# A change to a kernel

A Trainium2 kernel in raw Bass. Each change is traced through the code before it is run; then its result is given, and at the end why.

## The inputs

From the reference program:

~~~python
D_MODEL = 1024
BATCH = 1
SEQ = 256
DEPTH = 2
GRID_W = 64
CTX_LEN = 256
HEAD_DIM = 64
EPS = 1e-6
NEG = -1e30
FOURIER_WIDTH = D_MODEL // 2
FOURIER_GROUPS = 4
FOURIER_GROUP_CH = FOURIER_WIDTH // FOURIER_GROUPS
WIN_Q_HEADS = (D_MODEL // 2) // HEAD_DIM
WIN_KV_HEADS = 2
WIN_RADIUS = 128
WIN_BLOCK = 128
EV_IN_WIDTH = FOURIER_WIDTH + (WIN_Q_HEADS + 2 * WIN_KV_HEADS) * HEAD_DIM
EV_OUT_WIDTH = FOURIER_WIDTH + WIN_Q_HEADS * HEAD_DIM
NA_HEADS = D_MODEL // HEAD_DIM
NA_KH = 8
NA_KW = 16
ROPE_THETA = 10000.0
ROPE_FREQS = HEAD_DIM // 4
D_FF = ((8 * D_MODEL // 3 + 255) // 256) * 256
N_EVEN = (DEPTH + 1) // 2
N_ODD = DEPTH // 2
DEPTH_2 = 1
N_META = 16
D_HY = 512
HY_GROUPS = 8
HY_SHORT = 3
HY_EMB = 33
HY_BANDS = (HY_EMB - 1) // 2
HY_FFN = 64
HY_TARGET = 1e-2
HY_DECAY_HI = 0.3
HY_DECAY_LO = 1.5
D_RG = 1024
RG_HEADS = 8
RG_HEAD_DIM = D_RG // RG_HEADS
RG_CONV = 4
RG_C = 8.0
PEER_HEADS = 8
N_KEYS = 128
N_EXPERTS = N_KEYS * N_KEYS
D_KEY = 256
def setup_inputs(seed=0):
    out = dict(first_inputs(seed))
    for name, value in second_inputs(seed + 1).items():
        if name != "x":
            out[name + "_2"] = value
    return out
def setup_inputs(seed=0):
    import zlib
    import numpy as np
    out = dict(_drawn_inputs(seed))
    spreads = {}
    factors = {'norm1_g': 5.924,
     'norm2_g': 3.662,
     'ev_q_norm': 8.0,
     'ev_k_norm': 8.0,
     'ev_sink': 8.0,
     'od_q_norm': 8.0,
     'od_k_norm': 8.0,
     'od_rel_bias': 8.0,
     'g_final_2': 24.985,
     'b_gate_2': 54.832,
     'hy_freq_2': 37.477,
     'rg_gate_b_2': 200.0,
     'g_ffn_2': 200.0,
     'meta_2': 8.0,
     'g_mix_2': 8.0,
     'hy_conv_b_2': 8.0,
     'hy_w1_2': 2.699,
     'hy_b1_2': 2.699,
     'hy_w2_2': 2.814,
     'hy_b2_2': 3.702,
     'hy_w3_2': 2.704,
     'hy_b3_2': 3.581,
     'rg_conv_b_2': 64.0,
     'rg_gate_w_2': 18.192,
     'rg_lambda_2': 60.672}
    for name, (base, spread) in spreads.items():
        noise = np.random.default_rng([zlib.crc32(name.encode()), seed]).standard_normal(out[name].shape)
        drawn = base * np.exp(spread * noise) if base else spread * noise
        out[name] = __import__('jax').numpy.asarray(drawn.astype(out[name].dtype))
    for name, factor in factors.items():
        out[name] = (out[name] * factor).astype(out[name].dtype)
    return out
~~~

## The kernel

This version passes the check below. Parts that the changes do not touch are left out, as marked.

~~~python
from contextlib import ExitStack
import numpy as np
import concourse.bass as bass
from concourse import mybir
F32 = mybir.dt.float32
F32R = mybir.dt.float32r
U32 = mybir.dt.uint32
ALU = mybir.AluOpType
ACT = mybir.ActivationFunctionType
AX = mybir.AxisListType.X
P = 128
D = 1024
DC = D // P
L = 256
C = 256
T = L + C
QT = L // P
FF = 2816
FC = FF // P
HD = 64
EPS = 1e-6
NEG = -1e30
META = 16
LT = META + L
HY = 512
HC = HY // P
RC = 8
EMB = 33
HF = 64
FQ = 384
TTW = [128, 128, LT - 256]
KEYS = 128
# ... lines 33 to 38 stand in the diff
RING = 6
PARTS = 3
LB = 3
LOWEST = -3.0e38
OWN1 = 3
OWNP = 5
CONDW = 42
GROUP = 2
STREAM = [("ada0a", 16), ("ev_in", 10), ("ada0b", 32), ("ada1a", 16), ("ev_out", 8), ("ffn_gu0", 2 * FC), ("ffn_d0", FC),
          ("od_in", 24), ("ada1b", 32), ("od_out", 8), ("ffn_gu1", 2 * FC), ("ffn_d1", FC),
          ("w_in2a", 16), ("rg_gate0", 2), ("w_in2b", 12), ("w_in2c", 6), ("rg_gate1", 2), ("w_in2d", 10), ("rg_out", 8),
          ("hy_out", 4), ("w_out2", 8), ("wq", 16), ("peer0", AHEAD), ("peerx", EXTRA),
          ("peer", 2 * KEYS - DONE)]
SLOT = {}
_at = 0
for _n, _c in STREAM:
    SLOT[_n] = _at
    _at += _c
NSLOTS = _at
SPLIT = ("ev_in", "ev_out", "ffn_gu0", "ffn_d0", "od_in", "ffn_gu1", "ffn_d1", "w_in2a", "w_in2b", "w_in2c", "w_in2d",
         "wq", "peer0", "peer")
ORD = {}
KIND = []
_n = [0, 0]
for _name, _c in STREAM:
    _k = _name in SPLIT
    ORD[_name] = _n[_k]
    for _i in range(_c):
        KIND.append((_k, _n[_k], _name, _i))
        _n[_k] += 1
HALF = RING // 2
_base = SLOT["peerx"]
KEEP = [(_base + HALF + _i) % RING for _i in range(HALF)]
# ... lines 72 to 81 stand in the diff
    LAST.append(_held[_r][-1] if _r in _held else None)
    _held.setdefault(_r, []).append(_s)
    LOADS.append(len(_held[_r]))
TILES = [("ev_in", 10), ("ev_out", 8), ("ffn_gu0", 2 * FC), ("ffn_d0", 8), ("od_in", 16), ("od_out", 8),
         ("ffn_gu1", 2 * FC), ("ffn_d1", 8), ("w_in2a", 16), ("rg_gate0", 16), ("w_in2b", 12),
         ("w_in2c", 6), ("rg_gate1", 16), ("w_in2d", 10), ("rg_out", 8), ("hy_out", 8), ("w_out2", 8), ("wq", 16), ("peer0", AHEAD)]
TILE = {}
_at = 0
for _n, _c in TILES:
    TILE[_n] = _at
    _at += _c
PARAMS = [("c", 16), ("ada_b", 96), ("n1g", 16), ("n2g", 16), ("gmix", 8), ("gffn", 8), ("qkg", 4),
          ("sink", 8), ("hcw", 36), ("hcb", 12), ("hskip", 4), ("rcw", 64), ("rcb", 16), ("rgb", 32),
          ("rlam", 16), ("bgate", 16), ("hyb", 4)]
MIX = [(_n, _j) for _n in ("w_in2a", "w_in2b", "w_in2c", "w_in2d") for _j in range(dict(TILES)[_n])]
PAR = {}
_at = 0
for _n, _c in PARAMS:
    PAR[_n] = _at
    _at += _c
NPAR = _at
X0 = 0
H0 = 4096
P0 = 12288
SQ0 = 20480
# ... lines 107 to 124 left out
XC0, RG0, IG0, TG0, HFW0 = (14144 + 2176 * _i for _i in range(5))
# ... lines 126 to 172 left out
def extra_until(q):
    return 0 if q < 0 else min(EXTRA * DC, DC + (EXTRA - 1) * DC * (q + 1) // EXTRA_HALVES)
# ... lines 175 to 180 left out
ROUNDS = (KEYS - 2 - DONE) // 3
def up_block(e):
    return 2 * (e - 1) - DONE
def spread_block(e):
    return min(2 * e + 3, KEYS + e) - DONE
def build(nc, t, out):
    with ExitStack() as ctx:
        small_zone = ctx.enter_context(nc.sbuf_tensor("small_zone", [P, NSMALL], F32))
        ring = ctx.enter_context(nc.sbuf_tensor("weight_ring", [P, RING * 1024], F32))
# ... lines 190 to 221 left out
        w_parts = ctx.enter_context(nc.sbuf_tensor("w_parts", [P, PARTS * 2 * 1024], F32R))
# ... lines 223 to 234 left out
        wp = [w_parts[:, r * 2048:(r + 1) * 2048].rearrange("p (h n) -> p h n", h=2) for r in range(PARTS)]
        ap_ = a_parts[:, :].rearrange("p (r h n) -> p r h n", r=3, h=2)
        twins = [ctx.enter_context(nc.psum_tensor(f"banks{2 * i}", [P, 1024], F32)) for i in range(4)]
        bank = [twins[i // 2][:, i % 2 * 512:(i % 2 + 1) * 512] for i in range(8)]
# ... lines 239 to 259 left out
        kept = [ring[:, r * 1024 + j * L:r * 1024 + (j + 1) * L] for r in KEEP for j in range(1024 // L)]
# ... lines 261 to 265 left out
        landed = [sem(f"weights_landed{r}") for r in range(RING)]
# ... lines 267 to 366 left out
        gate_psum = sem("expert_gates_summed")
        gate_copied = sem("expert_gates_copied")
        extra_ready = sem("extra_expert_products_ready")
        extra_gelu = sem("extra_expert_gelu_ready")
        extra_gated = sem("extra_expert_activations_gated")
        fin_hi = sem("input_high_parts")
        seeded = sem("residual_in_sum")
# ... lines 374 to 377 left out
        gate_kept = sem("later_gates_copied")
# ... lines 379 to 387 left out
        ea_ready = sem("expert_activations_ready")
        ev_used = sem("expert_activations_used")
# ... lines 390 to 431 left out
        mask_e = view(MASKE0, QT, T)
        bias = [[view(BIAS0 + (2 * qt + g) * 8 * L, 8, L) for g in range(2)] for qt in range(QT)]
        mask_o = view(MASKO0, QT, L)
        stat = view(ST0, 4, 2 * UNITS)
        QKN = [5, 16]
        CHUNKS = [[(4 + j, T, j // 4, SQ0 + j * T, R0 + j * T) for j in range(5)],
                  [(j, [L, T][j // 8], 2 + j // 8, SQ10 + j % 2 * T, R10 + j % 2 * T) for j in range(16)]]
        def keys_of(l, qt):
            return T if l == 1 or qt < QT else C
        def pairs(l):
            return [(pair, qt) for pair in range(ATT[l]["pairs"]) for qt in range(ATT[l]["qt"])]
        def head(half):
            return slice(64 * half, 64 * half + 64)
        def evacuated(eng, name, count):
            eng.wait_ge(tile_free, TILE[name] + count)
        VBANKS = [[3, 6, 7, 2], [0, 1, 3, 6]]
        def down_blocks(m):
            return min(FC, (FC * (m + 1) - 1) // 8 + 3)
        block = ctx.enter_context(nc.Block())
        @block.sync
        def _(sp):
            def load(s):
                sp.dma_start(slot(s), t["stream"][s, :, :]).then_inc(landed[PLACE[s]], 16)
            for s in range(RING):
                load(s)
# ... lines 457 to 464 stand in the diff
                    return extra_ready, i + 1
                if name in ("ada0a", "ada1a") and KIND[last + 1][0]:
                    return ada_rows, 1 + (name == "ada1a")
                if KIND[last + 1][0]:
                    return tile_free, TILE[name] + dict(TILES)[name]
                return blocks_used, n + 2
            s = RING
            while s < NSLOTS:
                sem_, v = release(s)
                run = 1
                while (s + run < NSLOTS and release(s + run) == (sem_, v + run)
                       and PLACE[s + run] == (PLACE[s] + run) % RING and LAST[s + run] == s + run - RING):
                    run += 1
                if run < 2 * RING or LAST[s] != s - RING:
                    sp.wait_ge(sem_, v)
                    load(s)
                    s += 1
                    continue
                with sp.Fori(0, run // RING) as i:
                    for j in range(RING):
                        sp.wait_ge(sem_, i * RING + (v + j))
                        src = t["stream"][bass.ds(i * RING + (s + j), 1), :, :].rearrange("a p n -> p (a n)")
                        sp.dma_start(slot(s + j), src).then_inc(landed[PLACE[s + j]], 16)
                s += run // RING * RING
# ... lines 489 to 493 left out
        def _(pe):
            def weights(s, i=None):
                v = 16 * LOADS[s]
                pe.wait_ge(landed[PLACE[s]], v if i is None else i * 16 + v)
                return slot(s).rearrange("p (k m) -> p k m", k=8)
            def bank_of(n, i=None):
                if n >= LB:
                    pe.wait_ge(tile_free, n - LB + 1 if i is None else i * RING + (n - LB + 1))
                return bank[n % LB]
            def project(name, count, rhs, w, start=0, until=None, normed_by=None):
                s0, n0 = SLOT[name], TILE[name]
                def tile(j, i=None):
                    wb = weights(s0 + j, i)
                    o = bank_of(n0 + j, i)
                    for k in range(DC):
                        if j == 0 and normed_by is not None:
# ... lines 510 to 518 left out
                rounds = count // RING
                if rounds >= 2:
                    with pe.Fori(0, rounds) as i:
                        for j in range(RING):
                            tile(j, i)
                    rest = range(rounds * RING, count)
# ... lines 525 to 528 left out
            def packed(name, tiles, chunks, rhs, w):
                for m in range(tiles):
                    o = bank_of(TILE[name] + m)
                    for k in range(chunks):
                        b = m * chunks + k
                        if b % 8 == 0:
                            wb = weights(SLOT[name] + b // 8)
# ... lines 536 to 539 left out
            def ada(phase, name, b, row, first, last):
                wb = weights(SLOT[name] + b).rearrange("p k m -> p (k m)")
# ... lines 542 to 586 left out
            def project_and_sum(name, rhs, w, k, phase=None):
                for m in range(DC):
                    project(name, DC, rhs, w, m, m + 1)
                    if m == 0 and phase is not None:
# ... lines 591 to 717 left out
            def split_block(n, i=None, parts=None):
                pe.wait_ge(w_lo, n + 1 if i is None else i * RING + (n + 1))
                return (fwp if parts is None else parts)[n % PARTS].rearrange("p h (k m) -> p h k m", k=DC)
            def split_tile(name, j, w, i=None, k_norm=None):
                wb = split_block(ORD[name] + j, i)
                o = bank_of(TILE[name] + j, i)
                for k in range(DC):
                    if k_norm is not None:
# ... lines 726 to 745 left out
            def gate_up(l, w):
                name = f"ffn_gu{l}"
                rounds = 2 * FC // RING
                split_first(name, w, 2 * l + 1)
                for j in range(2, RING):
                    split_tile(name, j, w)
                with pe.Fori(1, rounds) as i:
                    for j in range(RING):
                        split_tile(name, j, w, i)
                for j in range(rounds * RING, 2 * FC):
# ... lines 756 to 830 left out
            def rg_gates(d):
                pe.wait_ge(xc_ready, d + 1)
                name = f"rg_gate{d}"
                for m in range(16):
                    o = bank_of(TILE[name] + m)
                    if m % 8 == 0:
                        wb = weights(SLOT[name] + m // 8)
# ... lines 838 to 975 left out
            for e in range(AHEAD):
                query_tile("peer0", e)
            evacuated(pe, "peer0", AHEAD)
# ... lines 979 to 981 left out
                    mm = pe.transpose(bank[n][:, tt * P:(tt + 1) * P], view(at, QT, P)[:, tt, :], ident)
                mm.then_inc(picks_t, 1)
            pe.wait_ge(picks_copied, 3)
            one1, one2 = view(OH10, 16, P), second_rows[:, :].rearrange("p (j n) -> p j n", j=16)
            def extra_step(n):
                x, k = divmod(n, DC)
                wb = weights(SLOT["peerx"] + x) if k == 0 else slot(SLOT["peerx"] + x).rearrange("p (k m) -> p k m", k=8)
                if k == 0 and x >= 2:
                    pe.wait_ge(extra_gelu, x - 1)
                mm = pe.matmul(bank[5 + x % 2][:, 0:L], wb[:, k, :], N2[:, k, :], start=(k == 0), stop=(k == DC - 1))
                if k == DC - 1:
                    mm.then_inc(extra_ready, 1)
            def gate_tokens(q):
                h = q % 2
                pe.wait_ge(oh1, (q + 1) * OWN1)
                pe.wait_ge(oh2, q + 1)
                if q >= 2:
                    pe.wait_ge(gate_copied, q - 1)
                for j in range(8):
                    if j == OWN1:
                        pe.wait_ge(oh1_act, q + 1)
                    if j == OWNP:
                        pe.wait_ge(oh1_pool, q + 1)
                    mm = pe.matmul(twins[h][:, j * P:(j + 1) * P], one1[:, 8 * h + j, :], one2[:, 8 * h + j, :],
# ... lines 1006 to 1023 stand in the diff
                pe.wait_ge(w_lo, B + b + 1 if i is None else i * RING + (B + b + 1))
                w = wp[(B + b) % PARTS].rearrange("p h (k m) -> p h k m", k=DC)
                o = bank[e % 3]
                def high_product(k):
                    return pe.matmul(o[:, :], w[:, 0, k, :], n2p[:, :, k, :], start=(k == 0), stop=(k == DC - 1))
                def low_product(k):
                    return pe.matmul(o[:, 0:L], w[:, 1, k, :], n2p[:, 0, k, :], start=False, stop=False)
                high_product(0).then_inc(parts_begun, 1)
                low_product(0)
                for k in range(1, DC):
                    low_product(k)
                    mm = high_product(k)
                mm.then_inc(eu_ready, 1)
            def spread(e, b, i=None, last=False):
                pe.wait_ge(ea_ready, e + 1 if i is None else i * 3 + (e + 1))
                pe.wait_ge(w_lo, B + b + 1 if i is None else i * RING + (B + b + 1))
                for n in range(4):
                    for m, (ha, hw) in enumerate(TERMS):
                        mm = pe.matmul(acc[n][:, :], ap_[:, e % 3, ha, (n // 2) * P:(n // 2 + 1) * P],
                                       wp[(B + b) % PARTS][:, hw, (n % 2) * 512:(n % 2 + 1) * 512], start=False,
                                       stop=(last and m == 2), skip_group_check=True)
                        if n == 0 and m == 0:
                            mm.then_inc(parts_begun, 1)
                    if last:
                        mm.then_inc(acc_ready, 1)
                if not last:
# ... lines 1050 to 1055 stand in the diff
                up(e + 2, up_block(e + 2))
                spread(e, spread_block(e))
            with pe.Fori(1, ROUNDS) as i:
                for e in range(DONE, DONE + 3):
                    up(e + 2, up_block(e + 2), i)
                    spread(e, spread_block(e), i)
            for e in range(DONE + 3 * ROUNDS, KEYS):
                if e + 2 < KEYS:
                    up(e + 2, up_block(e + 2))
                spread(e, spread_block(e), last=(e == KEYS - 1))
        @block.scalar
        def _(act):
            links = [0]
            def link(ins):
                links[0] += 1
                ins.then_inc(act_chain, 1)
                act.wait_ge(act_chain, links[0])
            def square(k, c):
                if c == DC - 1:
                    act.activation(stat[:, 3, 0:1], ones[:, 0:1], ACT.Sqrt)
                evacuated(act, BEFORE[k], c + 1)
                if k == 4:
                    act.activation(norms[4]["sq"][:, c, META:LT], HR[:, c, META:LT] if c >= 3 else X[:, c, 0:L],
                                   ACT.Square).then_inc(squares_ready, 1)
                    return
# ... lines 1081 to 1086 left out
            def norm(k):
# ... lines 1088 to 1094 left out
                if k == 2:
                    high("od_in", PARTS - 1, begun=False)
                if k == 4:
                    high_mix(1)
                if k == 0:
                    ada_copy(0)
                    for b in range(PARTS - 1):
                        high("ev_in", b)
# ... lines 1103 to 1120 left out
            def project_in(l, name, j, first):
                if l == 0 and j == 0:
                    high(name, PARTS - 1)
# ... lines 1124 to 1131 left out
                if j + PARTS < dict(STREAM)[name]:
                    high(name, j + PARTS)
# ... lines 1134 to 1150 left out
            def attention(l):
                u0 = l * PAIRS
                us = pairs(l)
                for i in range(PAIRS + 2):
                    if l == 0 and i == PAIRS:
                        for b in range(PARTS - 1):
                            high("ev_out", b, None, owp)
# ... lines 1158 to 1173 left out
            def high(name, b, i=None, parts=None, begun=True):
                s, n = SLOT[name] + b, ORD[name] + b
                v = 16 * LOADS[s]
                act.wait_ge(landed[PLACE[s]], v if i is None else i * 16 + v)
                if n >= PARTS and begun:
                    act.wait_ge(parts_begun, n - PARTS + 2 if i is None else i * RING + (n - PARTS + 2))
                parts = fwp if parts is None else parts
                act.activation(parts[n % PARTS][:, 0, :], slot(s), ACT.Copy).then_inc(w_hi, 1)
            def high_mix(b):
                high(*MIX[b], None, mwp)
            def ffn(l, w):
                name = f"ffn_gu{l}"
                for m in range(FC):
# ... lines 1187 to 1190 left out
                    for b in (2 * m + 3, 2 * m + 4):
                        if b < 2 * FC:
                            high(name, b)
                        else:
                            high(f"ffn_d{l}", b - 2 * FC)
                done = PARTS
                for m in range(DC):
                    until = down_blocks(m)
                    for b in range(done, until):
                        high(f"ffn_d{l}", b)
                    done = until
                    if l == 0:
                        if m == DC - 1:
                            for b in range(PARTS - 1):
                                high("od_in", b)
# ... lines 1206 to 1213 left out
            def before_ffn(l):
                for c in range(DC):
                    if l == 0 and c + PARTS - 1 < DC:
                        high("ev_out", c + PARTS - 1, None, owp)
                    if c == DC - 1:
                        for b in range(PARTS - 1):
                            high(f"ffn_gu{l}", b)
                        high(f"ffn_gu{l}", PARTS - 1, begun=False)
# ... lines 1222 to 1255 left out
            for j in range(14, 16):
                high("od_in", j + 5)
                qk_root(1, j)
            high("od_in", 21)
            v_rows_out(0)
            for b in (22, 23):
                high("od_in", b)
# ... lines 1263 to 1348 left out
            for c in range(DC):
                if c == DC - 1:
                    for b in range(PARTS - 1):
                        high("wq", b, None, query_parts["wq"])
                square(5, c)
            norm(5)
            high("wq", PARTS - 1, None, query_parts["wq"])
# ... lines 1356 to 1363 left out
            for j in range(16):
# ... lines 1365 to 1368 left out
                if j < 15:
                    high(name, b, None, query_parts[name])
# ... lines 1371 to 1373 left out
            high("peer0", PARTS - 1, None, query_parts["peer0"])
            gates = view(0, KEYS, L)
            for e in range(AHEAD):
                if e == AHEAD - 2:
# ... lines 1378 to 1381 left out
                act.activation(gates[:, e, :], b[:, 0:L], ACT.Gelu_apprx_tanh).then_inc(tile_free, 1)
                if e + PARTS < AHEAD:
                    high("peer0", e + PARTS, None, query_parts["peer0"])
# ... lines 1385 to 1387 left out
            act.wait_ge(picks_copied, 3)
            for src, at in ((E1T0, NE1T0), (GT0, NGT0)):
                act.activation(view(at, L), view(src, L), ACT.Copy, scale=-1.0).then_inc(negated, 1)
            act.wait_ge(negated, 2)
            one1 = view(OH10, 16, P)
            later = view(AHEAD * L, L, KEYS - AHEAD)
            gt, ne1, ngt = view(GT0, L), view(NE1T0, L), view(NGT0, L)
            def first_rows(q):
                if q >= 2:
                    act.wait_ge(gate_psum, q - 1)
                rows = one1[:, 8 * (q % 2) + OWN1:8 * (q % 2) + OWNP, :]
                for m in range(OWNP - OWN1):
                    j = 8 * q + OWN1 + m
                    last = act.activation(rows[:, m, :], iota, ACT.Square, bias=ne1[:, j:j + 1])
                last.then_inc(key_distance, 1)
                act.wait_ge(key_distance, q + 1)
                for m in range(OWNP - OWN1):
                    j = 8 * q + OWN1 + m
                    last = act.activation(rows[:, m, :], rows[:, m, :], ACT.Relu, bias=gt[:, j:j + 1], scale=ngt[:, j:j + 1])
                last.then_inc(oh1_act, 1)
            def gates_out(q):
                act.wait_ge(gate_psum, q + 1)
                act.activation(later[:, 8 * q:8 * q + 8, :],
                               twins[q % 2][:, :].rearrange("p (t e) -> p t e", t=8)[:, :, AHEAD:], ACT.Copy).then_inc(gate_kept, 1)
            def extra(x):
# ... lines 1413 to 1419 stand in the diff
                    first_rows(q)
# ... lines 1421 to 1428 stand in the diff
                act.activation(view(HALF0 + e % 3 * L, L), bank[e % 3][:, L:2 * L], ACT.Copy).then_inc(half_copied, 1)
            def gelu(e, i=None):
                n = e + 1 - DONE
# ... lines 1432 to 1439 stand in the diff
            for e in range(DONE, DONE + 3):
                high("peer", up_block(e + 2), None, wp)
                copy_half(e + 1)
                high("peer", spread_block(e), None, wp)
                gelu(e + 1)
            with act.Fori(1, ROUNDS) as i:
                for e in range(DONE, DONE + 3):
                    high("peer", up_block(e + 2), i, wp)
                    copy_half(e + 1, i)
                    high("peer", spread_block(e), i, wp)
                    gelu(e + 1, i)
            for e in range(DONE + 3 * ROUNDS, KEYS):
                if e + 2 < KEYS:
                    high("peer", up_block(e + 2), None, wp)
                if e + 1 < KEYS:
                    copy_half(e + 1)
                high("peer", spread_block(e), None, wp)
                if e + 1 < KEYS:
                    gelu(e + 1)
            act.activation(stat[:, 3, 0:1], ones[:, 0:1], ACT.Sqrt)
            def final_root(tt):
                act.wait_ge(yvar_ready, tt + 1)
                act.activation(stat[:, 1, tt:tt + 1], stat[:, 1, tt:tt + 1], ACT.Sqrt, bias=small("eps"),
                               scale=1.0 / D).then_inc(ystd_ready, 1)
            for n in range(4):
# ... lines 1465 to 1469 left out
        def _(dve):
# ... lines 1471 to 1475 left out
            def ts(o, a, s1, s2, op0, op1=None):
                if op1 is None:
# ... lines 1478 to 1658 left out
            def low(name, b, i=None, parts=None):
                s, n = SLOT[name] + b, ORD[name] + b
                dve.wait_ge(w_hi, n + 1 if i is None else i * RING + (n + 1))
                parts = fwp if parts is None else parts
# ... lines 1663 to 1969 left out
                    dve.tensor_copy(pair_rows(CHF, tt, g), pair_rows(CH, tt, g))
                    last = dve.tensor_copy(pair_rows(CLF, tt, g), pair_rows(CL, tt, g))
                link(last)
                for half, (rank, dst) in enumerate(((CHF0, E1F0), (CLF0, E2F0))):
                    span = slice(2 * g * TOPK, 2 * (g + 1) * TOPK)
                    link(tt_(EQ, view(rank, QT, P)[:, :, span].unsqueeze(3).broadcast_to([P, QT, 2 * TOPK, TOPK]),
                             ranks.unsqueeze(1).unsqueeze(1).broadcast_to([P, QT, 2 * TOPK, TOPK]), ALU.is_equal))
                    for tt in range(QT):
                        e = EQ[:, tt].rearrange("p (j n) k -> p j n k", j=2)
                        key = TIh[:, tt * PH + 2 * g:tt * PH + 2 * g + 2, half, :]
                        last = tt_(e, e, key.unsqueeze(2).broadcast_to([P, 2, TOPK, TOPK]), ALU.mult)
                    link(last)
                    link(dve.tensor_reduce(view(dst, QT, P)[:, :, span], EQ, AX, ALU.add))
            dve.wait_ge(cs_exp, 1)
            GS = view(GM0, NP)
            link(dve.tensor_reduce(GS, GV, AX, ALU.add))
            link(dve.reciprocal(GS, GS))
            tt_(GV, GV, GS.unsqueeze(2).broadcast_to([P, NP, TOPK]), ALU.mult).then_inc(picks_ready, 1)
            dve.wait_ge(picks_copied, 3)
            dve.wait_ge(ks_copied, 8)
            keys = bank[4][:, 0:P]
            dve.tensor_copy(keys, iota).then_inc(psum_iota, 1)
            dve.wait_ge(psum_iota, 1)
            one1, one2 = view(OH10, 16, P), second_rows[:, :].rearrange("p (j n) -> p j n", j=16)
            later = view(AHEAD * L, L, KEYS - AHEAD)
# ... lines 1995 to 2001 stand in the diff
            def rows(i=None):
                def col(v, j, n=1):
                    return v[:, j:j + n] if i is None else v[:, bass.ds(i * 16 + j, n)]
                for g in range(2):
                    if i is not None:
                        dve.wait_ge(gate_psum, i * 2 + (g - 1))
                    tt_(one2[:, 8 * g:8 * g + 8, :], col(e2, 8 * g, 8).unsqueeze(2).broadcast_to([P, 8, P]),
                        keys.unsqueeze(1).broadcast_to([P, 8, P]), ALU.is_equal).then_inc(oh2, 1)
                    for j in range(8 * g, 8 * g + OWN1):
                        ts(one1[:, j, :], keys, col(e1, j), col(gt, j), ALU.is_equal, ALU.mult).then_inc(oh1, 1)
                    if i is not None:
                        gate_ahead(g, i)
            rows()
            with dve.Fori(1, L // 16) as i:
                rows(i)
            for h in range(2):
                gate_ahead(h)
# ... lines 2019 to 2027 stand in the diff
                dve.wait_ge(a_hi, e + 1)
                tt_(ap_[:, e % 3, 1, :], a, ap_[:, e % 3, 0, :].bitcast(F32), ALU.subtract).then_inc(ea_ready, 1)
            def add_halves(e, i=None):
                n = e + 1 - DONE
                dve.wait_ge(half_copied, n if i is None else i * 3 + n)
                o = bank[e % 3]
                tt_(o[:, 0:L], o[:, 0:L], view(HALF0 + e % 3 * L, L), ALU.add).then_inc(half_sum, 1)
            def activate(e, i=None):
                p = bank[e % 3][:, 0:L]
                n = e + 1 - DONE
                dve.wait_ge(gelu_ready, n if i is None else i * 3 + n)
                c = e - AHEAD
                g = later[:, :, c:c + 1] if i is None else later[:, :, bass.ds(i * 3 + c, 1)]
                tt_(p.unsqueeze(2), p.unsqueeze(2), g, ALU.mult).then_inc(a_full, 1)
                dve.wait_ge(a_full, n if i is None else i * 3 + n)
                if i is not None:
                    dve.wait_ge(ev_used, i * 3 + (e - 2))
                elif e >= 3:
                    dve.wait_ge(ev_used, e - 2)
                dve.tensor_copy(ap_[:, e % 3, 0, :], p).then_inc(a_hi, 1)
                dve.wait_ge(a_hi, e + 1 if i is None else i * 3 + (e + 1))
                tt_(ap_[:, e % 3, 1, :], p, ap_[:, e % 3, 0, :].bitcast(F32), ALU.subtract).then_inc(ea_ready, 1)
# ... lines 2050 to 2055 stand in the diff
            activate(DONE)
            for e in range(DONE, DONE + 3):
                low("peer", up_block(e + 2), None, wp)
                add_halves(e + 1)
                low("peer", spread_block(e), None, wp)
                activate(e + 1)
            with dve.Fori(1, ROUNDS) as i:
                for e in range(DONE, DONE + 3):
                    low("peer", up_block(e + 2), i, wp)
                    add_halves(e + 1, i)
                    low("peer", spread_block(e), i, wp)
                    activate(e + 1, i)
            for e in range(DONE + 3 * ROUNDS, KEYS):
                if e + 2 < KEYS:
                    low("peer", up_block(e + 2), None, wp)
                if e + 1 < KEYS:
                    add_halves(e + 1)
                low("peer", spread_block(e), None, wp)
                if e + 1 < KEYS:
                    activate(e + 1)
            dve.wait_ge(gfinal_in, 16)
            y, gf = view(Y0, QT, 2, 512), view(GF0, 2, 512)
            def final_mean(tt):
                dve.wait_ge(ysq_ready, 2 * tt + 2)
                v = stat[:, 1, tt:tt + 1]
# ... lines 2081 to 2092 left out
        def _(pool):
# ... lines 2094 to 2153 left out
            def low(name, b):
                s, n = SLOT[name] + b, ORD[name] + b
# ... lines 2156 to 2160 left out
            for b in range(AHEAD):
# ... lines 2162 to 2165 left out
            def stage(slot, j, i=None):
                w = 8 - OWNP
                for n, at in enumerate((E1T0, GT0)):
                    v = view(at, L + 16)
                    last = pool.tensor_copy(staged[:, slot, n, 0:w], v[:, j:j + w] if i is None else v[:, bass.ds(i * 16 + j, w)])
                last.then_inc(keys_staged, 1)
            def first_rows(g):
                for n in range(8 - OWNP):
                    last = pool.tensor_scalar(one1[:, 8 * g + OWNP + n, :], iota, staged[:, g, 0, n:n + 1],
                                              staged[:, g, 1, n:n + 1], ALU.is_equal, ALU.mult)
                last.then_inc(oh1_pool, 1)
            stage(0, OWNP)
            for g in range(2):
                pool.wait_ge(keys_staged, g + 1)
                if g:
                    pool.wait_ge(oh1_pool, g)
                stage(1 - g, 8 * g + 8 + OWNP)
                first_rows(g)
            with pool.Fori(1, L // 16) as i:
                for g in range(2):
                    pool.wait_ge(gate_psum, i * 2 + (g - 1))
                    pool.wait_ge(keys_staged, i * 2 + (g + 1))
                    pool.wait_ge(oh1_pool, i * 2 + g)
                    stage(1 - g, 8 * g + 8 + OWNP, i)
                    first_rows(g)
            pool.wait_ge(extra_gelu, EXTRA)
# ... lines 2192 to 2197 stand in the diff
            pool.dma_start(view(GF0, D), t["g_final"].rearrange("(a n) -> a n", a=1).broadcast_to([P, D])).then_inc(gfinal_in, 16)
def tables():
    f = np.float32
    smalls = np.zeros((P, NSM), f)
    smalls[:, SM["ident"]:SM["ident"] + P] = np.eye(P)
    smalls[:, SM["ones"]:SM["ones"] + P] = 1
    smalls[:, SM["eps"]] = EPS
    smalls[:, SM["block"]:SM["block"] + P] = np.kron(np.eye(2), np.ones((64, 64)))
    perm = np.zeros((P, P), f)
    for m in range(P):
        if m % 32 < 16:
            perm[m + 16, m] = -1
        else:
            perm[m - 16, m] = 1
    smalls[:, SM["perm"]:SM["perm"] + P] = perm
    smalls[:, SM["iota"]:SM["iota"] + P] = np.arange(P)
    smalls[:, SM["iota16"]:SM["iota16"] + 16] = np.arange(16)
    smalls[::32, SM["strip"]:SM["strip"] + 4] = np.eye(4)
    smalls[:, SM["pick"]:SM["pick"] + 12] = (np.arange(P) % 32)[:, None] == np.arange(12)
    tok = np.arange(L)
    inv = np.power(f(10000.0), -np.arange(16, dtype=f) / f(16)).astype(f)
    ang = np.concatenate([(tok // 64).astype(f)[:, None] * inv, (tok % 64).astype(f)[:, None] * inv], 1)
    cos, sin = np.ones((P, T), f), np.zeros((P, T), f)
    for m in range(P):
        a = ang[:, (m % 64) // 32 * 16 + m % 16].astype(np.float64)
# ... lines 2223 to 2226 left out
    chan = np.concatenate([np.cos(c) * scale, np.sin(c) * scale], 1)
    toks = np.stack([np.cos(n), -np.sin(n)]).reshape(2, 2, P, L).transpose(2, 0, 1, 3).reshape(P, -1)
    dft_even = np.concatenate([chan, toks], 1).astype(f)
# ... lines 2230 to 2253 left out
    z = np.concatenate([tt[:, None], np.cos(bw), -np.sin(bw)], 1)
    return dict(smalls=smalls, rope_cos=cos, rope_sin=sin, dft_even=dft_even, mask_even=mask_even,
                mask_odd=np.ascontiguousarray(mask_odd), dft_cos=rows(np.cos(a), FQ), dft_sin=rows(np.sin(a), FQ),
                idft_cos=rows(((np.cos(a) * wf) / N).T, LT), idft_sin=rows(((np.sin(a) * wf) / N).T, LT),
                decay=np.concatenate([rows(dec, HY), rows(decb, HY)], 1), hyena_z=z.T.astype(f))
def tiled(w):
    k, m = w.shape[0] // P, w.shape[1] // P
    return packed8(w.reshape(k, P, m, P).transpose(2, 0, 1, 3).reshape(m * k, P, P))
def packed8(parts):
    return np.ascontiguousarray(parts.reshape(-1, 8, P, P).transpose(0, 2, 1, 3)).reshape(-1, P, 8 * P)
def by_token(w):
    return np.ascontiguousarray(w.reshape(4, 2, P, 2, 512).transpose(3, 0, 2, 1, 4)).reshape(-1, P, 8 * P)
def woven(a, b):
    return np.stack([a, b], 1).reshape(-1, P, 8 * P)
def layout(x):
    pair = np.concatenate([np.arange(64) + 64 * h for j in range(4) for h in (j, j + 4)])
    ev_in, ev_out = x["ev_w_in"][0], x["ev_w_out"][0]
    od_in = x["od_w_in"][0]
    ev_in = np.concatenate([ev_in[:, :512], ev_in[:, 512 + pair], ev_in[:, 1024:]], 1)
    ev_out = np.concatenate([ev_out[:512], ev_out[512 + pair]], 0)
    u = np.ascontiguousarray(x["peer_u_2"][0].reshape(KEYS, KEYS, DC, P).transpose(1, 3, 2, 0)).reshape(KEYS, P, D)
    v = x["peer_v_2"][0].reshape(KEYS, KEYS, D).transpose(1, 0, 2)
    parts = {
        "ev_in": tiled(ev_in), "ev_out": tiled(ev_out),
        "od_in": np.concatenate([tiled(od_in[:, :2 * D]), by_token(od_in[:, 2 * D:])], 0), "od_out": tiled(x["od_w_out"][0]),
        "hy_out": tiled(x["hy_out_2"][0]),
# ... lines 2280 to 2286 stand in the diff
    parts["w_in2a"], parts["w_in2b"], parts["w_in2c"], parts["w_in2d"] = w2[:16], w2[16:28], w2[28:34], w2[34:]
    gates = packed8(x["rg_gate_w_2"][0].reshape(32, P, P))
    parts["rg_gate0"], parts["rg_gate1"] = gates[:2], gates[2:]
    for l in range(2):
        ada = x["ada_w"][l].reshape(DC, P, 6, 1024).transpose(2, 0, 1, 3).reshape(48, P, 1024)
        parts[f"ada{l}a"], parts[f"ada{l}b"] = ada[:16], ada[16:]
        parts[f"ffn_gu{l}"] = woven(tiled(x["ffn_w_gate"][l]), tiled(x["ffn_w_up"][l]))
        parts[f"ffn_d{l}"] = tiled(x["ffn_w_down"][l])
    stream = np.empty((NSLOTS, P, 1024), np.float32)
    for name, count in STREAM:
        assert parts[name].shape[0] == count, (name, parts[name].shape)
        stream[SLOT[name]:SLOT[name] + count] = parts.pop(name)
    def cols(a):
        a = np.asarray(a)
        return a.reshape(-1, P).T
    def twice(a):
        return np.concatenate([a, a])[:, None]
    def pad(a):
        return np.concatenate([a, np.zeros(P - HF, np.float32)])[:, None]
    vals = {
        "c": np.stack([x["c"][0].reshape(DC, P).T, x["c_ctx"].reshape(DC, P).T], 2).reshape(P, 16),
        "ada_b": cols(x["ada_b"]), "n1g": cols(x["norm1_g"]), "n2g": cols(x["norm2_g"]),
        "gmix": cols(x["g_mix_2"]), "gffn": cols(x["g_ffn_2"]),
        "qkg": np.concatenate([twice(x[n][0]) for n in ("ev_q_norm", "ev_k_norm", "od_q_norm", "od_k_norm")], 1),
        "sink": np.broadcast_to(x["ev_sink"], (P, 8)),
# ... lines 2312 to 2314 left out
        "hyb": np.concatenate([pad(x["hy_b1_2"][0]), pad(x["hy_freq_2"][0, 0]), pad(x["hy_b2_2"][0]), pad(x["hy_freq_2"][0, 1])], 1),
    }
    params = np.concatenate([vals[n] for n, _ in PARAMS], 1)
# ... lines 2318 to 2322 left out
    return dict(
        stream=stream, params=params, xT=x["x"][0].T, ctxT=x["ctx"][0].T, metaT=x["meta_2"].T, rel_bias=rb,
        hy_w1=x["hy_w1_2"][0], hy_w2=x["hy_w2_2"][0],
        hy_w3=np.concatenate([x["hy_w3_2"][0], x["hy_b3_2"]], 0),
# ... lines 2327 to 2343 left out
~~~

## The check

Each version is built for the chip and then run in the instruction-level simulator with its race detector on. The run must end, and the outputs must be finite and agree with the reference within bounds. A version can fail by a data race, a semaphore race, a deadlock, NaN or inf, wrong values, a read of memory that it has not written, or a refusal by the build. The simulator fills memory that was never written with NaN and refuses most reads of bytes that still belong to an earlier tile. The race detector takes semaphore waits and drains, with what follows from them, as order. Queue order serves between TensorE's matmuls and transposes, except in the row-tile case below; on another engine it does not order a compute instruction's write after an earlier compute instruction's read, whatever the distance. It also counts as data races, when nothing orders them, two engines on one PSUM bank and 32-partition quadrant, reads included; two matmuls from different row tiles of one tiling mode into one bank and quadrant; and two Pool instructions in which different Q7 cores both read or both write the same 16 partitions, the cores being counted from each operand's start partition. A wait on an engine's compute instruction covers its earlier compute instructions. Most reads of SBUF or PSUM bytes last written under another tensor's name are refused, padding included.

## Change 1, to the kernel above

~~~diff
--- before.py
+++ after.py
@@ -33,6 +33,7 @@
 AHEAD = 37
 EXTRA = 12
 DONE = AHEAD + EXTRA
+FIRST = 6
 EXTRA_HALVES = 28
 PH = 8
 TOPK = 16
@@ -72,10 +73,10 @@
 PLACE, LOADS, LAST = [], [], []
 _held = {}
 for _s, (_k, _o, _name, _i) in enumerate(KIND):
-    if _name == "peerx" or _name == "peer" and _i < EXTRA:
+    if _name == "peerx" or _name == "peer" and _i < FIRST + EXTRA:
         _r = (_base + _i % HALF) % RING
     elif _name == "peer":
-        _r = (_base + HALF + _i - EXTRA) % RING
+        _r = (_base + HALF + _i - FIRST - EXTRA) % RING
     else:
         _r = _s % RING
     PLACE.append(_r)
@@ -457,8 +458,8 @@
             def release(s):
                 last = LAST[s]
                 split, n, name, i = KIND[last]
-                if KIND[s][2] == "peer" and EXTRA <= KIND[s][3] < EXTRA + HALF:
-                    return ea_ready, (KIND[s][3] - EXTRA + 1) * (1024 // L)
+                if KIND[s][2] == "peer" and FIRST + EXTRA <= KIND[s][3] < FIRST + EXTRA + HALF:
+                    return ea_ready, FIRST + (KIND[s][3] - FIRST - EXTRA + 1) * (1024 // L)
                 if split:
                     return w_lo, n + 1
                 if name == "peerx":
@@ -1006,18 +1007,26 @@
                                    start=True, stop=True)
                 mm.then_inc(gate_psum, 1)
             pe.wait_ge(ks_copied, 8)
-            for q in range(L // 8):
-                for n in range(extra_until(q - 1), extra_until(q)):
-                    extra_step(n)
-                gate_tokens(q)
-            pe.wait_ge(extra_gelu, EXTRA)
             acc = [bank[4 + n] for n in range(4)]
-            for n in range(4):
+            def seed(n):
                 for j in range(4):
                     c, tt = (n % 2) * 4 + j, n // 2
                     mm = pe.matmul(acc[n][:, j * P:(j + 1) * P], HR[:, c, META + tt * P:META + (tt + 1) * P], ident,
                                    start=(j == 0), stop=False, skip_group_check=True)
-            mm.then_inc(seeded, 1)
+                mm.then_inc(seeded, 1)
+            for q in range(L // 8):
+                for n in range(extra_until(q - 1), extra_until(q)):
+                    extra_step(n)
+                if q == L // 8 - 3:
+                    seed(3)
+                if q == L // 8 - 2:
+                    pe.wait_ge(extra_gelu, EXTRA - 1)
+                    seed(1)
+                if q == L // 8 - 1:
+                    pe.wait_ge(extra_gelu, EXTRA)
+                    seed(2)
+                gate_tokens(q)
+            seed(0)
             pe.wait_ge(gate_copied, L // 8)
             B = ORD["peer"]
             def up(e, b, i=None):
@@ -1050,6 +1059,7 @@
                     mm.then_inc(ev_used, 1)
             for e in range(DONE):
                 spread(e, e)
+            pe.wait_ge(gate_kept, L // 8)
             up(DONE, DONE)
             up(DONE + 1, DONE + 1)
             for e in range(DONE, DONE + 3):
@@ -1413,7 +1423,7 @@
                 act.wait_ge(extra_ready, x + 1)
                 act.activation(kept[x], bank[5 + x % 2][:, 0:L], ACT.Gelu_apprx_tanh).then_inc(extra_gelu, 1)
             act.wait_ge(w_lo, ORD["peer0"] + AHEAD)
-            for q in range(L // 8 + 2):
+            for q in range(L // 8 + 1):
                 if q >= 2:
                     gates_out(q - 2)
                 if q < L // 8:
@@ -1421,8 +1431,6 @@
                 for x in range(EXTRA):
                     if extra_until(q - 3) < (x + 1) * DC <= extra_until(q - 2):
                         extra(x)
-            act.wait_ge(gate_copied, L // 8)
-            s0 = SLOT["peer"]
             def copy_half(e, i=None):
                 n = e + 1 - DONE
                 act.wait_ge(eu_ready, n if i is None else i * 3 + n)
@@ -1432,8 +1440,11 @@
                 act.wait_ge(half_sum, n if i is None else i * 3 + n)
                 b = bank[e % 3][:, 0:L]
                 act.activation(b, b, ACT.Gelu_apprx_tanh).then_inc(gelu_ready, 1)
-            act.wait_ge(seeded, 1)
-            for b in range(DONE + 2):
+            act.wait_ge(seeded, 4)
+            high("peer", 0, None, wp)
+            act.wait_ge(gate_copied, L // 8)
+            gates_out(L // 8 - 1)
+            for b in range(1, DONE + 2):
                 high("peer", b, None, wp)
             copy_half(DONE)
             gelu(DONE)
@@ -1995,7 +2006,10 @@
             e1, e2, gt = view(E1T0, L), view(E2T0, L), view(GT0, L)
             gates = view(0, KEYS, L)
             def gate_ahead(h, i=None):
-                dve.wait_ge(gate_kept, L // 8 - 1 + h if i is None else i * 2 + (h - 1))
+                if i is None and h == 1:
+                    dve.wait_ge(gate_psum, L // 8)
+                else:
+                    dve.wait_ge(gate_kept, L // 8 - 1 + h if i is None else i * 2 + (h - 1))
                 a = (gates[:, 0:AHEAD, L - 16 + 8 * h:L - 8 + 8 * h] if i is None
                      else gates[:, 0:AHEAD, bass.ds(i * 16 + (8 * h - 16), 8)]).rearrange("p e t -> p t e")
                 tt_(a, twins[h][:, :].rearrange("p (t e) -> p t e", t=8)[:, :, 0:AHEAD], a, ALU.mult).then_inc(gate_copied, 1)
@@ -2019,9 +2033,12 @@
             dve.wait_ge(gate_copied, L // 8)
             s0 = SLOT["peer"]
             def gated(e):
-                a = kept[e] if e < EXTRA else gates[:, e - EXTRA, :]
-                if e < EXTRA:
-                    dve.wait_ge(extra_gated, e + 1)
+                x = e - FIRST
+                if 0 <= x < EXTRA:
+                    a = kept[x]
+                    dve.wait_ge(extra_gated, x + 1)
+                else:
+                    a = gates[:, e if x < 0 else e - EXTRA, :]
                 if e >= 3:
                     dve.wait_ge(ev_used, e - 2)
                 dve.tensor_copy(ap_[:, e % 3, 0, :], a).then_inc(a_hi, 1)
@@ -2050,6 +2067,7 @@
             for e in range(DONE):
                 low("peer", e, None, wp)
                 gated(e)
+            dve.wait_ge(gate_kept, L // 8)
             for b in range(DONE, DONE + 2):
                 low("peer", b, None, wp)
             add_halves(DONE)
@@ -2192,6 +2210,8 @@
             pool.wait_ge(gate_kept, L // 8)
             later = view(AHEAD * L, L, KEYS - AHEAD)
             for x in range(EXTRA):
+                if x:
+                    pool.wait_ge(ev_used, x)
                 a = kept[x].unsqueeze(2)
                 pool.tensor_tensor(a, a, later[:, :, x:x + 1], ALU.mult).then_inc(extra_gated, 1)
             pool.wait_ge(ea_ready, KEYS)
@@ -2280,7 +2300,7 @@
         "rg_out": tiled(x["rg_out_2"][0]), "w_out2": tiled(x["w_out_2"][0]), "wq": tiled(x["peer_wq_2"][0]),
         "peer0": u[:AHEAD],
         "peerx": u[AHEAD:DONE],
-        "peer": np.concatenate([v[AHEAD:DONE], v[:AHEAD], u[DONE:DONE + 2], woven(u[DONE + 2:], v[DONE:-2]), v[-2:]], 0),
+        "peer": np.concatenate([v[:FIRST], v[AHEAD:DONE], v[FIRST:AHEAD], u[DONE:DONE + 2], woven(u[DONE + 2:], v[DONE:-2]), v[-2:]], 0),
     }
     w2 = x["w_in_2"][0]
     w2 = tiled(np.concatenate([w2[:, 1536:3584], w2[:, :1536], w2[:, 3584:]], 1))
~~~

### Trace

1. The diff in order.
- `FIRST = 6` is new.
- Placement: peer blocks 0 to 17 (before, 0 to 11) use the three non-kept ring slots.
- `release`: blocks 18 to 20 wait on `ea_ready` with new values.
- PE: seeding of `acc` (banks 4 to 7) is split into `seed(3)`, `seed(1)`, `seed(2)` inside the gate loop and `seed(0)` after it; `seeded` now rises to 4.
- PE: a `gate_kept` wait comes before `up(DONE)`.
- ACT: the loop has 33 trips; `gates_out(31)` moves behind `high("peer", 0)` and a `gate_copied` wait.
- DVE: the last `gate_ahead` waits `gate_psum`; `gated` maps new indices; a `gate_kept` wait is added.
- Pool: `ev_used` pacing.
- `layout`: the `peer` rows are reordered.

2. Data order. The stream is now `v[:6]`, `v[37:49]`, `v[6:37]`, which is 6+12+31 = 49 blocks. `gated(0..5)` reads `gates[:, e, :]`; `gated(6)` reads `kept[0]`; `gated(17)` reads `kept[11]`; `gated(18)` reads `gates[:, 6, :]`; `gated(48)` reads `gates[:, 36, :]`. Each activation meets the row set of the same expert. Pool multiplies `kept[x]` by `later[:, :, x]`, expert 37+x, as in `v[37+x]`. The order agrees.

3. Ring placement. peerx 9, 10, 11 sit at offsets 0, 1, 2 from `_base`; peer 0, 1, 2 follow them there and release on `extra_ready` 10, 11, 12. Peer 3 to 17 have the holder three earlier and wait on its `w_lo`. Peer 18, 19, 20 take offsets 3, 4, 5, the KEEP slots. Peer 21, 22, 23 return to offsets 0, 1, 2, whose holders are 15, 16, 17, so `LAST[s] == s - RING`; peer 24 follows 18. The pattern is periodic by six from block 18, before the loops' first block 51, so `i * 16` on `landed` and the static `slot(s)` hold. The old offset, `_i - 12`, and the new, `_i - 18`, agree modulo 6.

4. May a KEEP slot be overwritten too early? Each slot holds 1024/256 = 4 kept tiles. Block 18 waits `ea_ready` 6+4 = 10: `gated(9)` reads `kept[3]`. Block 19 waits 14: `gated(13)` reads `kept[7]`. Block 20 waits 18: `gated(17)` reads `kept[11]`. `ea_ready` is raised by the subtract, the later of the two reads of `a`, and Pool's write of `kept[x]` precedes it through `extra_gated`. No early overwrite.

5. Can SP, Pool and DVE cycle? Block 18 needs `gated(9)`, which needs blocks up to 9, issued before it. Pool at x waits `ev_used` x, that is `spread(x-1)`, which needs `gated(x-1)`; that needs only `extra_gated` x-6. For x = 11, `gated(10)` needs `extra_gated` 5. No cycle, and `ev_used` is raised by PE alone.

6. Seeds against bank readers. `extra_until(27)` is 8+88 = 96, so every extra product is issued by q = 27. Bank 5 holds even x, last x = 10; `seed(1)` at q = 30 waits `extra_gelu` 11, covering x = 0 to 10. Bank 6 holds odd x, last x = 11; `seed(2)` at q = 31 waits 12. On ACT, `extra(10)` falls at q = 27 and `extra(11)` at q = 29 (`extra_until(26)` = 92 < 96). Those trips need at most `gate_psum` 28, which PE has already issued, so these waits cannot hang.

7. Bank 4 holds `keys`, read by DVE in `rows`. Does `seed(0)` overwrite it during a read? `gate_tokens(31)` first waits `oh1` 96 and `oh2` 32, the full counts of those reads, and `seed(0)` follows. Bank 7 at q = 29: extra uses only 5 and 6, and gates use 0 to 3. Earlier users lie behind `picks_copied`, `ks_copied` and the `oh1`, `oh2` and `oh1_act` waits, each covering earlier work of its engine.

8. Accumulation bits. In each seed j = 0 has start and j = 1 to 3 write other columns of the same bank. The Trainium skill's PSUM page says that start clears the whole bank's bits over the quadrants and that a later matmul overwrites where the bit is clear. All four column groups are therefore seeded, and the spreads, with `start=False`, add to them. No gate matmul enters banks 4 to 7.

9. The last gate group. `gate_ahead(1)` waits `gate_psum` 32 and reads twins[1], banks 2 and 3. Could ACT read those banks at the same time? ACT's `gates_out(30)` reads twins[0]. `gates_out(29)` ended before `gate_copied` 30, which PE required before q = 31. `gates_out(31)` waits `gate_copied` 32, so it starts after DVE. `gate_ahead(0)` still waits `gate_kept` 31. The order of the two readers is merely reversed for the last group.

10. Hang at that point? ACT waits `seeded` 4, which needs `gate_tokens(31)`; this needs `oh1_act` 32 from `first_rows(31)`, already issued, and `gate_copied` 30. `high("peer", 0)` then needs its landed block and `parts_begun` from finished peer0 blocks. `gate_copied` 32 needs only `gate_psum` 32 and `gate_kept` 31 on DVE. Then `high("peer", 1)` needs ORD of peer begun blocks, all from earlier blocks. `high("peer", 2)` needs `spread(0)`, fed by `gated(0)`, which no longer depends on Pool. It proceeds.

11. Consumers of `gates_out(31)`. Pool waits `gate_kept` 32 before reading `later`. DVE has the new `gate_kept` wait before `activate`. PE waits both `gate_copied` and `gate_kept` 32 before `up(49)` and `up(50)` write banks 1 and 2. All three are covered.

12. Lost waits. `gated(0..5)` no longer waits on Pool. It writes `ap_` only, and reads `gates` behind DVE's `gate_copied` 32. `wp` block 0 is written by ACT after `seeded` 4, which covers all PE gate work. Pool's trailing `stage` touches `staged`, E1T0 and GT0, not `a_parts`; E1T0 and GT0 share bytes with `w_parts`, but that `stage` comes before Pool's last `oh1_pool` increment, which PE waits for in `gate_tokens(31)`, before `seeded` 4. `copy_half` writes HALF0 only after `up(49)`, hence after all of `gated`, thus after Pool. `s0` removed on ACT has no printed use there; `high` has its own. The final ACT lines 1465 to 1469 are left out.

13. Weighing. No fault follows from the printed lines. The riskiest new access is the swapped reading of banks 2 and 3 for group 31, closed by ACT's `act.wait_ge(gate_copied, L // 8)` and PE's `pe.wait_ge(gate_kept, L // 8)`; next is bank 5, closed by `pe.wait_ge(extra_gelu, EXTRA - 1)`. The forecast is a pass.

Verdict before the run: it passes the check (chance of passing: 88 in 100).

### Result

The version passed the check.

## Why change 1 passed

A near version failed with a data race:

~~~text
PsumBankConflict: PSUM bank conflict (core 0): Activation READ(banks2) and the earlier DVE READ(banks2) both use PSUM bank 2, partitions 0-31, and nothing orders them: the earlier instruction is DVE instruction #1654 and engine Activation is only synchronized with DVE instructions through #1652.
Prior Instruction I-15333 : DVE TensorTensor wait:S[expert_gates_summed]>=32 out=[dt.float32@main_zone_set+248:[[32768, 128], [1, 8], [256, 37]]] in=[dt.float32@banks2_set:[[1024, 128], [128, 8], [1, 37]], dt.float32@main_zone_set+248:[[32768, 128], [1, 8], [256, 37]]] op=AluOpType.mult  update:S[expert_gates_copied]++1
[cut]
~~~

From that version to this one:

~~~diff
--- before.py
+++ after.py
@@ -1424,5 +1424,5 @@
                 act.activation(kept[x], bank[5 + x % 2][:, 0:L], ACT.Gelu_apprx_tanh).then_inc(extra_gelu, 1)
             act.wait_ge(w_lo, ORD["peer0"] + AHEAD)
-            for q in range(L // 8 + 2):
+            for q in range(L // 8 + 1):
                 if q >= 2:
                     gates_out(q - 2)
@@ -1432,6 +1432,4 @@
                     if extra_until(q - 3) < (x + 1) * DC <= extra_until(q - 2):
                         extra(x)
-            act.wait_ge(gate_copied, L // 8)
-            s0 = SLOT["peer"]
             def copy_half(e, i=None):
                 n = e + 1 - DONE
@@ -1444,5 +1442,8 @@
                 act.activation(b, b, ACT.Gelu_apprx_tanh).then_inc(gelu_ready, 1)
             act.wait_ge(seeded, 4)
-            for b in range(DONE + 2):
+            high("peer", 0, None, wp)
+            act.wait_ge(gate_copied, L // 8)
+            gates_out(L // 8 - 1)
+            for b in range(1, DONE + 2):
                 high("peer", b, None, wp)
             copy_half(DONE)
~~~

The easiest place to break is the last gate group. For `h == 1`, DVE's final `gate_ahead` waits `gate_psum` 32 instead of `gate_kept` 32, so it may read `twins[1]` (banks 2 and 3) as soon as PE finishes. ACT's `gates_out(31)` reads the same banks, and its own wait is also only `gate_psum` 32.

What keeps it right is `act.wait_ge(gate_copied, L // 8)` directly before `gates_out(L // 8 - 1)`: ACT starts only after DVE's last multiply.

The near version ran the ACT loop for `L // 8 + 2` trips, so `gates_out(31)` ran inside the loop, ahead of its `gate_copied` wait. Its message names that pair: an Activation read of `banks2` against DVE I-15333, which waits `expert_gates_summed` 32 and raises `expert_gates_copied`, in bank 2, partitions 0-31, with Activation synchronized only through DVE #1652.

In the original kernel, DVE's wait for `gate_kept` 32 ordered the same two reads the other way.

The deciding rule, that two engines may not use one PSUM bank and 32-partition quadrant unordered, reads included, is in the message and in the Trainium skill's PSUM page, which reports `PSUM_COLLISION` for VectorE and ScalarE reads on trn2.

The trace in hindsight. The forecast was right. Step 9 decided it: it asked whether ACT and DVE could read banks 2 and 3 together, and closed that with ACT's `gate_copied` 32 wait, the line the near version lacked before `gates_out(31)`. Step 3 is false in "before the loops' first block 51": SP's loop run starts at block 21, and the `Fori(1, ROUNDS)` loops on PE, ACT and DVE start at block 57, while 51 to 56 are the unrolled round. The period of six already holds from block 18, so its finding stands. The remaining counts recompute, among them `extra_until(27)` = 96 and `ea_ready` 10, 14 and 18. The pass settles, for the simulator, the doubts on hangs and early overwrites. Step 12 leaves ACT's final lines open because they are left out.

To carry over. When a consumer's wait is relaxed from another reader's completion to the producer's, so that two engines' reads of one PSUM bank swap order, check that the other reader now waits for this consumer before its read, not merely later in its queue.
